# A change to a kernel

A Trainium2 kernel in Tile. Each change is traced through the code before it is run; then its result is given, and at the end why.

## The inputs

From the reference program:

~~~python
D_MODEL = 1024
BATCH = 1
SEQ = 256
DEPTH = 2
HEAD_DIM = 64
ROPE_DIM = HEAD_DIM // 4
ROPE_THETA = 500000.0
RMS_EPS = 1e-6
Q_BLOCK = 128
NEG_INF = -1e30
POS_BIG = 1e30
MOBA_HEADS = 6
MOBA_BLOCK = 256
MOBA_TOPK = 3
NSA_HEADS = 4
NSA_CMP_LEN = 32
NSA_CMP_STRIDE = 16
NSA_CMP_HIDDEN = 4 * HEAD_DIM
NSA_SLC_BLOCK = 64
NSA_SLC_TOPN = 16
NSA_WINDOW = 512
FOX_HEADS = 6
N_BRANCH = 3
MOBA_W = MOBA_HEADS * HEAD_DIM
NSA_W = NSA_HEADS * HEAD_DIM
FOX_W = FOX_HEADS * HEAD_DIM
IN_SPLITS = (MOBA_W,) * 4 + (NSA_W,) + (HEAD_DIM,) * 6 + (3 * NSA_HEADS, NSA_W) + (FOX_W,) * 3 + (FOX_HEADS, FOX_W, N_BRANCH * D_MODEL)
IN_COLS = sum(IN_SPLITS)
ATTN_SCALE = HEAD_DIM ** -0.5
kernel_name = "hybrid_moba_nsa_fox_gated"
_drawn_inputs = setup_inputs
def setup_inputs(seed: int = 0) -> dict:
    key = jax.random.key(seed)
    ks = jax.random.split(key, 16)
    f32 = jnp.float32
    def nrm(k, shape, scale):
        return jax.random.normal(k, shape, f32) * scale
    cmp_in = NSA_CMP_LEN * HEAD_DIM
    return {
        'x': nrm(ks[0], (BATCH, SEQ, D_MODEL), 1.0),
        'norm_g': 1.0 + nrm(ks[1], (DEPTH, D_MODEL), 0.02),
        'w_in': nrm(ks[2], (DEPTH, D_MODEL, IN_COLS), D_MODEL ** -0.5),
        'b_f': 3.0 + nrm(ks[3], (DEPTH, FOX_HEADS), 0.5),
        'b_gate': nrm(ks[4], (DEPTH, N_BRANCH * D_MODEL), 0.01),
        'moba_qk_g': 1.0 + nrm(ks[5], (DEPTH, 2, HEAD_DIM), 0.02),
        'nsa_q_g': 1.0 + nrm(ks[6], (DEPTH, HEAD_DIM), 0.02),
        'nsa_k_g': 1.0 + nrm(ks[7], (DEPTH, 3, HEAD_DIM), 0.02),
        'fox_qk_g': 1.0 + nrm(ks[8], (DEPTH, 2, HEAD_DIM), 0.02),
        'cmp_pe': nrm(ks[9], (DEPTH, 2, NSA_CMP_LEN, HEAD_DIM), 0.1),
        'cmp_w1': nrm(ks[10], (DEPTH, 2, cmp_in, NSA_CMP_HIDDEN), cmp_in ** -0.5),
        'cmp_w2': nrm(ks[11], (DEPTH, 2, NSA_CMP_HIDDEN, HEAD_DIM), NSA_CMP_HIDDEN ** -0.5),
        'w_up_moba': nrm(ks[12], (DEPTH, MOBA_W, D_MODEL), MOBA_W ** -0.5),
        'w_up_nsa': nrm(ks[13], (DEPTH, NSA_W, D_MODEL), NSA_W ** -0.5),
        'w_up_fox': nrm(ks[14], (DEPTH, FOX_W, D_MODEL), FOX_W ** -0.5),
        'w_out': nrm(ks[15], (DEPTH, D_MODEL, D_MODEL), D_MODEL ** -0.5),
    }
def setup_inputs(seed=0):
    import zlib
    import numpy as np
    out = dict(_drawn_inputs(seed))
    spreads = {}
    factors = {'norm_g': 6.865,
     'b_gate': 8.0,
     'moba_qk_g': 8.0,
     'nsa_q_g': 8.0,
     'nsa_k_g': 8.0,
     'fox_qk_g': 8.0,
     'cmp_pe': 4.179}
    for name, (base, spread) in spreads.items():
        noise = np.random.default_rng([zlib.crc32(name.encode()), seed]).standard_normal(out[name].shape)
        drawn = base * np.exp(spread * noise) if base else spread * noise
        out[name] = __import__('jax').numpy.asarray(drawn.astype(out[name].dtype))
    for name, factor in factors.items():
        out[name] = (out[name] * factor).astype(out[name].dtype)
    return out
~~~

## The kernel

This version passes the check below. Parts that the changes do not touch are left out, as marked.

~~~python
from contextlib import ExitStack
import numpy as np
import concourse.bass as bass
import concourse.tile as tile
from concourse import mybir
from concourse._compat import with_exitstack
F32 = mybir.dt.float32
F32R = mybir.dt.float32r
AF = mybir.ActivationFunctionType
ALU = mybir.AluOpType
AX = mybir.AxisListType
PSUM = bass.MemoryType.PSUM
S, D, L, HD = 256, 1024, 2, 64
KD = D // 128
NT = S // 128
# ... lines 16 to 18 left out
MH, NH, FH = 6, 4, 6
CL, CS, CH = 32, 16, 256
NCMP = (S - CL) // CS + 1
NEG = -1e30
BIG = 3e38
C_MQ, C_MK, C_MV, C_MZ = 0, 384, 768, 1152
C_NQ, C_KW = 1536, 2048
C_FQ, C_FK, C_FV, C_FF = 2444, 2828, 3212, 3596
C_GL = 3986
K_TRI, K_MASK, K_CMASK, K_CM01 = 0, 128, 384, 448
K_COS, K_SIN, K_CROPE, K_SEL, K_E = 512, 544, 576, 608, 640
# ... lines 30 to 54 left out
    for kv in range(2):
        for part in range(2):
# ... lines 57 to 60 left out
    return np.eye(128, dtype=np.float32), k
@with_exitstack
def trunk(ctx, tc, x, norm_g, w_in, b_f, b_gate, moba_qk_g, nsa_q_g, nsa_k_g, fox_qk_g,
# ... lines 64 to 69 stand in the diff
    wst = ctx.enter_context(tc.tile_pool(name="wst", bufs=2))
    wsp = ctx.enter_context(tc.tile_pool(name="wsp", bufs=6))
    wk = ctx.enter_context(tc.tile_pool(name="wk", bufs=2))
    sm = ctx.enter_context(tc.tile_pool(name="sm", bufs=2))
    pacc = ctx.enter_context(tc.tile_pool(name="pacc", bufs=4, space=PSUM))
# ... lines 75 to 93 left out
    zer = const.tile([128, 1], F32, name="zer")
# ... lines 95 to 101 left out
    def bcast(src, off, *dims):
        return bass.AP(tensor=src.tensor, offset=src.offset + off, ap=[list(d) for d in dims])
    def small_loads():
        nc.scalar.dma_start(tabs, tabs_d)
        for r0, src, n in ((0, moba_qk_g, 4), (4, nsa_q_g, 2), (6, nsa_k_g, 6), (12, fox_qk_g, 4)):
            nc.scalar.dma_start(grow[r0:r0 + n], bcast(src, 0, (HD, n), (0, 2), (1, HD)))
            nc.scalar.dma_start(gbc[:, r0:r0 + n, :], bcast(src, 0, (0, 128), (HD, n), (1, 16)))
        nc.scalar.dma_start(ncg, bcast(nsa_k_g, 0, (0, 16), (3 * HD, L), (1, HD)))
        nc.scalar.dma_start(bfb, bcast(b_f, 0, (0, 128), (FH, L), (1, FH)))
        nc.scalar.dma_start(per, cmp_pe.rearrange("l v i d -> i l v d"))
        nc.scalar.dma_start(w2s, cmp_w2.rearrange("l v (c p) d -> p l v c d", p=128))
# ... lines 113 to 116 left out
    def first_consts():
        pg = pat.tile([128, 512], F32, name="at")
        T.transpose(pg[:, 0:16], rows, ident[0:16, 0:16])
        V.tensor_copy(ngc, pg[:, 0:16])
    def late_consts():
        V.memset(ones1, 1.0)
        G.memset(zer, 0.0)
        pg = pat.tile([128, 512], F32, name="at")
# ... lines 125 to 133 left out
        G.tensor_copy(cpos, zer.to_broadcast([128, S]))
        G.tensor_copy(cneg, zer.to_broadcast([128, S]))
    nosync = mybir.DependencyInfo(mybir.DependencyClass.NoSync, mybir.DependencyReason.DATA)
# ... lines 137 to 183 stand in the diff
            if len(shape) == 3:
                return a.rearrange("p (a b) -> p a b", a=shape[1])[:, :, 0:shape[2]]
            return a[:, 0:shape[1]]
        v, y, a = tile_("rs_v"), tile_("rs_y"), tile_("rs_a")
        V.tensor_scalar(v, src, mul, EPS, op0=ALU.mult, op1=ALU.add)
        after(A.activation(y, v, AF.Ln), pre)
        A.activation(y, y, AF.Exp, scale=-0.5)
        V.scalar_tensor_tensor(a, v, -0.5, y, op0=ALU.mult, op1=ALU.mult)
        V.tensor_tensor(a, a, y, op=ALU.mult)
        V.scalar_tensor_tensor(dst, a, 1.5, y, op0=ALU.add, op1=ALU.mult)
    def new_T():
        return [(pgs.tile([128, KD, 128], F32R, name="hT", tag="page"),
                 pgs.tile([128, KD, 128], F32R, name="lT", tag="page")) for _ in range(NT)]
    def transpose_split(dst, k0, blocks, gains=None):
        n = len(blocks)
        h, lo = dst[0][:, k0:k0 + n, :], dst[1][:, k0:k0 + n, :]
        ps = pat.tile([128, 512], F32, name="at")
        p3 = ps[:, 0:n * 128].rearrange("p (k c) -> p k c", k=n)
        for k in range(n):
            T.transpose(p3[:, k, :], blocks[k], ident)
        if gains is not None:
            f = wk.tile([128, 4, 128], F32, name="spl")[:, 0:n]
            V.tensor_tensor(f, p3, gains[:, :, None].to_broadcast([128, n, 128]), op=ALU.mult)
            p3 = f
        A.activation(h, p3, AF.Copy)
# ... lines 209 to 237 stand in the diff
                g = gbc[:, gain_row(key, l), :]
                rt = lay.tile([128, NT, 2, 16], F32, name="rtab_" + key)
                cv = tabs[:, K_COS:K_COS + 32].rearrange("p (t c) -> p t c", t=NT)
                sv = tabs[:, K_SIN:K_SIN + 32].rearrange("p (t c) -> p t c", t=NT)
                G.tensor_tensor(rt[:, :, 0, :], cv, g[:, None, 0:16].to_broadcast([128, NT, 16]), op=ALU.mult)
                G.tensor_tensor(rt[:, :, 1, 0:8], sv[:, :, 0:8],
                                g[:, None, 8:16].to_broadcast([128, NT, 8]), op=ALU.mult)
                G.tensor_tensor(rt[:, :, 1, 8:16], sv[:, :, 8:16],
                                g[:, None, 0:8].to_broadcast([128, NT, 8]), op=ALU.mult)
                sh["rtab"][key] = rt
        def evac(ps, t, col, n, dst):
            A.activation(dst, ps[t][:, col:col + n], AF.Copy, scale=sh["r"][:, t:t + 1])
        def sumsq(ss, ps, t, col, nh, h0=0):
            sq = wk.tile([128, 384], F32, name="sq")[:, 0:nh * HD]
            A.activation(sq, ps[t][:, col:col + nh * HD], AF.Square, scale=sh["r"][:, t:t + 1])
            V.tensor_reduce(ss[:, t, h0:h0 + nh], sq.rearrange("p (h d) -> p h d", d=HD), axis=AX.X, op=ALU.add)
        def head_factors(ss, nh):
            rr = sm.tile([128, NT, 8], F32, name="rr")[:, :, 0:nh]
            rsqrt(rr, ss[:, :, 0:nh], 1.0 / HD, (128, NT, nh))
            V.tensor_tensor(rr, rr, sh["r"][:, :, None].to_broadcast([128, NT, nh]), op=ALU.mult)
            return rr
# ... lines 259 to 268 left out
        def to_cols(q, dst, t, pairs, key):
            ps = pat.tile([128, 512], F32, name="at")
            p3 = ps[:, 0:pairs * 128].rearrange("p (k c) -> p k c", k=pairs)
            qf = q.rearrange("p h d -> p (h d)")
            for k in range(pairs):
# ... lines 274 to 312 stand in the diff
            p = wk.tile([128, 384], F32, name="p")
            pt = wk.tile([128, 384], F32, name="pt")
            for t in range(NT):
                nk = 128 * (t + 1)
                sp = ps[:, t * 128:t * 128 + nk]
                qs = slice(t * 128, (t + 1) * 128)
                T.matmul(sp, qT[lo:lo + HD, h // 2, qs], kTf(lo)[:, 0:nk], start=True, stop=not bias)
                if bias:
                    r = slice(lo, lo + 38)
                    T.matmul(sp, selr[r, h:h + 1].to_broadcast([38, 128]), cneg[r, 0:nk], start=False, stop=False)
                    T.matmul(sp, cpos[r, qs], selr[r, h:h + 1].to_broadcast([38, nk]), start=False, stop=True)
                u = wk.tile([128, 256], F32, name="u")[:, 0:nk]
                nm = sm.tile([128, 1], F32, name="nm", bufs=4)
                V.tensor_tensor_reduce(out=u, in0=sp, in1=tabs[:, K_MASK + 256 - nk:K_MASK + 256],
# ... lines 327 to 356 stand in the diff
            for t in range(NT):
                o = sh["om"][t][:, 384:640].rearrange("p (h d) -> p h d", d=HD)
                g = rsum[:, t, :, None].to_broadcast([128, NH, HD])
                if first:
                    V.tensor_tensor(o, bank[:, t], g, op=ALU.mult)
                else:
                    tmp = wk.tile([128, 512], F32, name="tmp", bufs=3)
# ... lines 364 to 378 stand in the diff
            sh["kT2"] = lay.tile([128, 2, S], F32, name="kT2")
            sh["kv"] = lay.tile([128, NT, 128], F32, name="kv")
            sh["vsl"] = lay.tile([128, NT, HD], F32, name="vsl")
            ss = new_ss()
            for t in range(NT):
                evac(ps, t, 256, 128, sh["kv"][:, t, :])
                sumsq(ss, ps, t, 0, 4)
# ... lines 386 to 393 stand in the diff
            sh["ng"] = lay.tile([128, NT, 12], F32, name="ng")
            ss = new_ss()
            for t in range(NT):
                sumsq(ss, ps, t, 0, 1)
# ... lines 398 to 414 stand in the diff
            for v in range(2):
                zf = wk.tile([128, 16, 16], F32, name="zf", bufs=1)
                V.tensor_tensor(zf, ps[:, 0:S].rearrange("p (a b) -> p a b", b=16),
                                peT[:, l, v * 16:v * 16 + 16][:, None, :].to_broadcast([128, 16, 16]), op=ALU.add)
                for kv in range(2):
                    r = slice(kv * 64, kv * 64 + 64)
                    zh = Z[v][r, :, 2 * kv, :].rearrange("p o b -> p b o")
# ... lines 422 to 452 stand in the diff
                         tabs[0:63, K_SEL:K_SEL + 30], start=True, stop=True)
            hid = ps[:, 0:64].rearrange("p (c j) -> p c j", c=2)[:, :, 0:30]
            sg = sm.tile([128, 2, 30], F32, name="sg")
            hs = sm.tile([128, 2, 30], F32, name="hs")
            A.activation(sg, hid, AF.Exp, scale=-1.0)
# ... lines 458 to 463 stand in the diff
                    T.matmul(ps[0:NCMP, kv * HD:(kv + 1) * HD], hs[:, c, kv * NCMP:(kv + 1) * NCMP],
                             w2s[:, l, kv, c, :], start=c == 0, stop=c == 1)
            kc = sm.tile([16, 2, HD], F32, name="kc")[0:NCMP]
            vc = sm.tile([16, HD], F32, name="vc")[0:NCMP]
# ... lines 468 to 479 left out
            G.tensor_tensor(rb[:, :, 0:8], kc[:, :, 8:16], cr[:, None, 16:24].to_broadcast([NCMP, 2, 8]), op=ALU.mult)
            G.tensor_tensor(rb[:, :, 8:16], kc[:, :, 0:8], cr[:, None, 24:32].to_broadcast([NCMP, 2, 8]), op=ALU.mult)
            G.tensor_tensor(kc[:, :, 0:16], ra, rb, op=ALU.add)
            kcb = lay.tile([128, 2, 32], F32, name="kcb")
# ... lines 484 to 495 stand in the diff
            wc = lay.tile([128, NT, 4], F32, name="wc")
            for t in range(NT):
                ps = pat.tile([128, 512], F32, name="at")
# ... lines 499 to 502 left out
                uc = wk.tile([128, 4, 32], F32, name="uc")
# ... lines 504 to 506 left out
                V.tensor_tensor(uc, s3, cm[:, None, :].to_broadcast([128, 4, 32]), op=ALU.add)
                V.tensor_reduce(mc, uc, axis=AX.X, op=ALU.max)
                V.tensor_tensor(uc, uc, mc[:, :, None].to_broadcast([128, 4, 32]), op=ALU.subtract)
# ... lines 510 to 519 stand in the diff
        def fz_post():
            ps = sh["ps_fz"]
            xf = sm.tile([128, NT, FH], F32, name="xf")
# ... lines 523 to 538 left out
            V.tensor_scalar(y, d, 2.0 / 17, 2.0 / 15, op0=ALU.mult, op1=ALU.add)
            for m in (13, 11, 9, 7, 5, 3, 1):
                V.tensor_tensor(y, y, d, op=ALU.mult)
# ... lines 542 to 547 stand in the diff
            T.matmul(ps[0:FH, 128:256], y[:, 1, :], tri, start=False, stop=True)
            cs = sm.tile([FH, S], F32, name="cs", bufs=1)
            A.activation(cs, ps[0:FH, 0:S], AF.Copy, scale=1.0 / SCALE)
            V.tensor_copy(cpos[0:FH], cs)
            hi = cpos[0:FH].bitcast(F32)
            for r in (0, 64):
                if r:
                    A.activation(cpos[r:r + FH], hi, AF.Copy)
                V.tensor_tensor(cpos[r + 32:r + 32 + FH], cs, hi, op=ALU.subtract)
# ... lines 557 to 688 stand in the diff
    import concourse.bacc as bacc
    from concourse.bass_utils import run_bass_kernel_spmd
# ... lines 691 to 696 left out
    args = [nc.dram_tensor(n, a.shape, mybir.dt.from_np(a.dtype), kind="ExternalInput").ap()
            for n, a in arrays.items()]
    args.append(nc.dram_tensor("out_0_dram", (1, S, D), F32, kind="ExternalOutput").ap())
# ... lines 700 to 703 left out
~~~

## The check

Each version is built for the chip and then run in the instruction-level simulator with its race detector on. The run must end, and the outputs must be finite and agree with the reference within bounds. A version can fail by a data race, a semaphore race, a deadlock, NaN or inf, wrong values, a read of memory that it has not written, or a refusal by the build. The simulator fills memory that was never written with NaN and refuses most reads of bytes that still belong to an earlier tile. Tile gives a tile its slot at its first write; tiles of one tag take their slots in the order in which the code first writes them, while other ready work may be reordered; a deadlock over slots is found when the kernel is built.

## Change 1, to the kernel above

~~~diff
--- before.py
+++ after.py
@@ -64,6 +64,8 @@
           cmp_pe, cmp_w1, cmp_w2, w_up_moba, w_up_nsa, w_up_fox, w_out, ident_d, tabs_d, out):
     nc = tc.nc
     V, A, G, T = nc.vector, nc.scalar, nc.gpsimd, nc.tensor
+    HEADS, LAG_S, LAG_P = 2, 3.0, 1.2
+    ctx.enter_context(tc.manual_schedule(engines={mybir.EngineType.PE}))
     const = ctx.enter_context(tc.tile_pool(name="const", bufs=1))
     lay = ctx.enter_context(tc.tile_pool(name="lay", bufs=1))
     pgs = ctx.enter_context(tc.tile_pool(name="pgs", bufs=18))
@@ -137,47 +139,92 @@
     def after(i, others):
         for o in others:
             tc.add_manual_dep(i.ins, o.ins.name, nosync, reason="one table set after the other")
-    def stream(loads, n):
-        parts = []
-        per_tile = 1024 // n
-        for block in loads:
-            st = wst.tile([128, 2048], F32, name="st")
+    clock = [0.0]
+    running, waiting = [], []
+    def unit(gen, deps=(), lag=1.5, limit=None):
+        u = {"gen": gen, "deps": list(deps), "lag": lag, "limit": limit, "at": 0.0, "done": None}
+        waiting.append(u)
+        return u
+    def advance(u):
+        try:
+            u["at"] = clock[0] + next(u["gen"])
+        except StopIteration:
+            u["done"] = clock[0]
+            running.remove(u)
+    def tick(us):
+        clock[0] += us
+        for u in list(running):
+            if u["at"] <= clock[0]:
+                advance(u)
+        for u in list(waiting):
+            if any(d["done"] is None or d["done"] + u["lag"] > clock[0] for d in u["deps"]):
+                continue
+            if u["limit"] and sum(r["limit"] is not None for r in running) >= u["limit"]:
+                continue
+            waiting.remove(u)
+            running.append(u)
+            advance(u)
+    def finish(*us):
+        while any(u["done"] is None for u in us):
+            tick(0.25)
+    AHEAD = 6
+    tiles = []
+    used = [0]
+    def chunk(blocks, n):
+        out_ = []
+        for block in blocks:
             kk = max(b for _, b, _ in block)
-            v = st[:, 0:kk * n].rearrange("p (k n) -> p k n", n=n)
-            for a, b, src in block:
+            st = {"block": block, "n": n, "kk": kk}
+            m = 1024 // n
+            for k in range(0, kk, m):
+                w_ = {"st": st, "k": k, "m": min(m, kk - k), "at": len(tiles)}
+                tiles.append(w_)
+                out_ += [(w_, i) for i in range(w_["m"])]
+        return out_
+    def split(w_):
+        st = w_["st"]
+        n, kk = st["n"], st["kk"]
+        if "t" not in st:
+            st["t"] = wst.tile([128, 2048], F32, name="st")
+            v = st["t"][:, 0:kk * n].rearrange("p (k n) -> p k n", n=n)
+            for a, b, src in st["block"]:
                 if isinstance(src, tuple):
                     for r, s_ in src:
                         nc.sync.dma_start(v[r, a:b], s_)
                 else:
                     nc.sync.dma_start(v[:, a:b], src)
-            for k in range(0, kk, per_tile):
-                m = min(per_tile, kk - k)
-                sv = st[:, k * n:(k + m) * n]
-                wh = wsp.tile([128, 1024], F32R, name="wh")
-                wl = wsp.tile([128, 1024], F32R, name="wl")
-                h, lo = wh[:, 0:m * n], wl[:, 0:m * n]
-                A.activation(h, sv, AF.Copy)
-                V.tensor_tensor(lo, sv, h.bitcast(F32), op=ALU.subtract)
-                for i in range(m):
-                    parts.append((h[:, i * n:(i + 1) * n], lo[:, i * n:(i + 1) * n]))
-        return parts
+        c = w_["m"] * n
+        sv = st["t"][:, w_["k"] * n:w_["k"] * n + c]
+        wh = wsp.tile([128, 1024], F32R, name="wh")
+        wl = wsp.tile([128, 1024], F32R, name="wl")
+        w_["h"], w_["l"] = wh[:, 0:c], wl[:, 0:c]
+        A.activation(w_["h"], sv, AF.Copy)
+        V.tensor_tensor(w_["l"], sv, w_["h"].bitcast(F32), op=ALU.subtract)
+    def part(p):
+        w_, i = p
+        while used[0] < min(w_["at"] + AHEAD, len(tiles)):
+            split(tiles[used[0]])
+            used[0] += 1
+        n = w_["st"]["n"]
+        return w_["h"][:, i * n:(i + 1) * n], w_["l"][:, i * n:(i + 1) * n]
     def rows_of(w, k0, k1, c0, n):
         return w[k0 * 128:k1 * 128, c0:c0 + n].rearrange("(k p) n -> p k n", p=128)
-    def stream_cols(w, c0, n):
-        return lambda: stream([[(0, 4, rows_of(w, 0, 4, c0, n))], [(0, 4, rows_of(w, 4, 8, c0, n))]], n)
+    def cols(w, c0, n):
+        return chunk([[(0, 4, rows_of(w, 0, 4, c0, n))], [(0, 4, rows_of(w, 4, 8, c0, n))]], n)
     def mm3(ps, sh, sl, wh, wl, first, last):
         T.matmul(ps, sh, wh, start=first, stop=False)
         T.matmul(ps, sh, wl, start=False, stop=False)
         T.matmul(ps, sl, wh, start=False, stop=last)
     def new_acc():
         return [pacc.tile([128, 512], F32, name="acc") for _ in range(NT)]
-    def dense(ps, act, parts, n, k0=0, t_outer=False):
-        last = len(parts) - 1
-        order = [(i, t) for t in range(NT) for i in range(last + 1)] if t_outer else \
-            [(i, t) for i in range(last + 1) for t in range(NT)]
-        for i, t in order:
-            h, lo = parts[i]
-            mm3(ps[t][:, 0:n], act[t][0][:, k0 + i, :], act[t][1][:, k0 + i, :], h, lo, i == 0, i == last)
+    def dense(ps, act, parts, n, ks=None, order=None):
+        ks = list(ks if ks is not None else range(len(parts)))
+        for i, t in order or [(i, t) for i in range(len(parts)) for t in range(NT)]:
+            h, lo = part(parts[i])
+            k = ks[i]
+            mm3(ps[t][:, 0:n], act[t][0][:, k, :], act[t][1][:, k, :], h, lo, i == 0, i == len(parts) - 1)
+            if order or t == NT - 1:
+                tick(3 * n * 0.00042 * (1 if order else NT))
     def rsqrt(dst, src, mul, shape, pre=()):
         def tile_(nm):
             a = sm.tile([128, 16], F32, name=nm)[0:shape[0]]
@@ -209,29 +256,29 @@
         V.tensor_tensor(lo, p3, h.bitcast(F32), op=ALU.subtract)
     def blocks_of(a, k0, n):
         return [a[:, k * 128:(k + 1) * 128] for k in range(k0, k0 + n)]
-    steps = []
-    state = {"sigs": [], "pre": None}
+    state = {"sigs": []}
     def layer(l):
         w = w_in[l]
         sh = {}
         exps, sigs = [], []
-        def add(load, mm, soon=(), then=()):
-            steps.append((load, list(soon), list(then), mm))
+        def begin():
+            sh["pre"] = A.preload_act_table_set("natural_log_exp_and_others")
+            after(sh["pre"], state["sigs"])
+            sh["om"] = [pgs.tile([128, D], F32, name=f"om{i}", tag="page") for i in range(NT)]
+            sh["ssq"] = sm.tile([128, NT], F32, name="ssq")
+            sh["hT"] = new_T()
+            sh["z"] = [pgs.tile([128, D], F32, name=f"z{t}", tag="page") for t in range(NT)]
         def start(t):
-            if t == 0:
-                sh["pre"] = A.preload_act_table_set("natural_log_exp_and_others")
-                after(sh["pre"], state["sigs"])
-                sh["om"] = [pgs.tile([128, D], F32, name=f"om{i}", tag="page") for i in range(NT)]
-                sh["ssq"] = sm.tile([128, NT], F32, name="ssq")
-                sh["hT"] = new_T()
+            if l:
+                yield 1.2
             for g in range(2):
                 transpose_split(sh["hT"][t], g * 4, blocks_of(xs[t], g * 4, 4),
                                 ngc[:, l * KD + g * 4:l * KD + g * 4 + 4])
+                yield 0.1
             A.activation(sh["om"][t], xs[t], AF.Square, accum_out=sh["ssq"][:, t:t + 1])
         def start_r():
             sh["r"] = lay.tile([128, NT], F32, name="rt")
             rsqrt(sh["r"], sh["ssq"], 1.0 / D, (128, NT), [sh["pre"]])
-            sh["z"] = [pgs.tile([128, D], F32, name=f"z{t}", tag="page") for t in range(NT)]
         def rope_tables():
             sh["rtab"] = {}
             for key in ("nq", "ns", "nw", "mq", "mk"):
@@ -274,39 +321,44 @@
                 T.transpose(p3[:, k, :], qf[:, k * 128:(k + 1) * 128], ident)
             gr = gain_row(key, l)
             A.activation(dst[:, :, t * 128:(t + 1) * 128], p3, AF.Copy, scale=gcol[:, gr:gr + 1])
-        def heads_to_cols(ps, rr, col, nh, key, dst):
-            for t in range(NT):
-                q = wk.tile([128, 6, HD], F32, name="qn")[:, 0:nh]
+        def heads_scaled(ps, rr, col, nh, key):
+            res = []
+            for t in range(NT):
+                q = wk.tile([128, 6, HD], F32, name="qn", bufs=4)[:, 0:nh]
+                res.append(q)
                 V.tensor_tensor(q, ps[t][:, col:col + nh * HD].rearrange("p (h d) -> p h d", d=HD),
                                 rr[:, t, 0:nh][:, :, None].to_broadcast([128, nh, HD]), op=ALU.mult)
                 if key in sh["rtab"]:
                     rope(q, key, t, nh)
-                to_cols(q, dst[:, 0:nh // 2], t, nh // 2, key)
-        def shared_key(ps, col, rr, i, key, which):
-            for t in range(NT):
-                q = wk.tile([128, 6, HD], F32, name="qn")[:, 0:2]
+            return res
+        def shared_scaled(ps, col, rr, i, key):
+            res = []
+            for t in range(NT):
+                q = wk.tile([128, 6, HD], F32, name="qn", bufs=4)[:, 0:2]
+                res.append(q)
                 V.tensor_scalar(q, ps[t][:, col:col + HD][:, None, :].to_broadcast([128, 2, HD]),
                                 rr[:, t, i:i + 1], None, op0=ALU.mult)
                 rope(q, key, t, 2)
-                to_cols(q, sh["kT2"][:, which:which + 1], t, 1, key)
+            return res
         def new_ss():
             return sm.tile([128, NT, 8], F32, name="ss")
         def qk_post(key):
-            def run():
-                ps = sh["ps_" + key]
-                sh["T_" + key] = pgs.tile([128, 3, S], F32, name="qkT", tag="page")
-                ss = new_ss()
-                for t in range(NT):
-                    sumsq(ss, ps, t, 0, 6)
-                heads_to_cols(ps, head_factors(ss, 6), 0, 6, key, sh["T_" + key])
-            return run
+            ps = sh["ps_" + key]
+            sh["T_" + key] = pgs.tile([128, 3, S], F32, name="qkT", tag="page")
+            ss = new_ss()
+            for t in range(NT):
+                sumsq(ss, ps, t, 0, 6)
+            qs = heads_scaled(ps, head_factors(ss, 6), 0, 6, key)
+            yield 6.0
+            for t in range(NT):
+                to_cols(qs[t], sh["T_" + key], t, 3, key)
+                yield 0.2
         def v_post(key):
-            def run():
-                ps = sh["ps_" + key]
-                sh[key] = pgs.tile([128, NT, 384], F32, name="v", tag="page")
-                for t in range(NT):
-                    evac(ps, t, 0, 384, sh[key][:, t, :])
-            return run
+            ps = sh["ps_" + key]
+            sh[key] = pgs.tile([128, NT, 384], F32, name="v", tag="page")
+            for t in range(NT):
+                evac(ps, t, 0, 384, sh[key][:, t, :])
+            yield 0
         def attend(qT, kTf, vf, h, bank, hb, rsum, bias=False):
             lo = (h % 2) * HD
             ps = pat.tile([128, 512], F32, name="at")
@@ -327,30 +379,40 @@
                                        scale=-SCALE, scalar=BIG, op0=ALU.add, op1=ALU.min, accum_out=nm)
                 exps.append(A.activation(p[:, t * 128:t * 128 + nk], u, AF.Exp, bias=nm, scale=-1.0,
                                          accum_out=rsum[:, t, hb:hb + 1]))
+            yield LAG_S
             pts = pat.tile([128, 512], F32, name="at")
             for s in range(3):
                 T.transpose(pts[:, s * 128:(s + 1) * 128], p[:, s * 128:(s + 1) * 128], ident)
             V.tensor_copy(pt, pts[:, 0:384])
+            yield LAG_P
             T.matmul(bank[:, 0, hb, :], pt[:, 0:128], vf(0), start=True, stop=True)
             T.matmul(bank[:, 1, hb, :], pt[:, 128:256], vf(0), start=True, stop=False)
             T.matmul(bank[:, 1, hb, :], pt[:, 256:384], vf(1), start=False, stop=True)
         def new_bank(nh):
             b = po.tile([128, 512], F32, name="o")
             return b[:, 0:NT * nh * HD].rearrange("p (t h d) -> p t h d", t=NT, h=nh)
-        def heads3(q, k, v, g, zc, bias):
-            def run():
-                bank = new_bank(3)
-                rsum = sm.tile([128, NT, 4], F32, name="rsum")[:, :, 0:3]
-                kT, vv = sh["T_" + k], sh[v]
-                for h3 in range(3):
-                    h = g * 3 + h3
-                    attend(sh["T_" + q], lambda lo: kT[lo:lo + HD, h // 2, :],
-                           lambda kt: vv[:, kt, h * HD:(h + 1) * HD], h, bank, h3, rsum, bias)
+        def group(nh, head, close, deps):
+            g = {}
+            def run(i):
+                if i == 0:
+                    g["bank"] = new_bank(nh)
+                    g["rsum"] = sm.tile([128, NT, 4], F32, name="rsum")[:, :, 0:nh]
+                yield from head(i, g["bank"], g["rsum"])
+                g["n"] = g.get("n", 0) + 1
+                if g["n"] == nh:
+                    close(g["bank"], g["rsum"])
+            return [unit(run(i), deps, 1.5, HEADS) for i in range(nh)]
+        def heads3(q, k, v, g, zc, bias, deps):
+            def head(h3, bank, rsum):
+                h = g * 3 + h3
+                return attend(sh["T_" + q], lambda lo: sh["T_" + k][lo:lo + HD, h // 2, :],
+                              lambda kt: sh[v][:, kt, h * HD:(h + 1) * HD], h, bank, h3, rsum, bias)
+            def close(bank, rsum):
                 V.reciprocal(rsum, rsum)
                 for t in range(NT):
                     V.tensor_tensor(sh["om"][t][:, zc + g * 192:zc + g * 192 + 192].rearrange("p (h d) -> p h d", d=HD),
                                     bank[:, t], rsum[:, t, :, None].to_broadcast([128, 3, HD]), op=ALU.mult)
-            return run
+            return group(3, head, close, deps)
         def gated(bank, rsum, b, first=False):
             V.reciprocal(rsum, rsum)
             V.tensor_tensor(rsum, rsum, sh["ng"].rearrange("p t (h b) -> p t h b", b=3)[:, :, :, b], op=ALU.mult)
@@ -364,15 +426,11 @@
                     o1 = tmp[:, 0:256].rearrange("p (h d) -> p h d", d=HD)
                     V.tensor_tensor(o1, bank[:, t], g, op=ALU.mult)
                     G.tensor_tensor(o, o, o1, op=ALU.add)
-        def nsa_heads(b, v):
-            def run():
-                bank = new_bank(4)
-                rsum = sm.tile([128, NT, 4], F32, name="rsum")
-                for h in range(NH):
-                    attend(sh["nqT"], lambda lo: sh["kT2"][lo:lo + HD, b, :], lambda kt: sh[v][:, kt, :],
-                           h, bank, h, rsum)
-                gated(bank, rsum, b + 1, b == 0)
-            return run
+        def nsa_heads(b, v, deps):
+            def head(h, bank, rsum):
+                return attend(sh["nqT"], lambda lo: sh["kT2"][lo:lo + HD, b, :], lambda kt: sh[v][:, kt, :],
+                              h, bank, h, rsum)
+            return group(4, head, lambda bank, rsum: gated(bank, rsum, b + 1, b == 0), deps)
         def post_a():
             ps = sh["ps_a"]
             sh["nqT"] = lay.tile([128, 2, S], F32, name="nqT")
@@ -386,8 +444,15 @@
                 sumsq(ss, ps, t, 384, 1, h0=4)
                 evac(ps, t, 448, HD, sh["vsl"][:, t, :])
             rr = head_factors(ss, 5)
-            heads_to_cols(ps, rr, 0, 4, "nq", sh["nqT"])
-            shared_key(ps, 384, rr, 4, "ns", 0)
+            qs = heads_scaled(ps, rr, 0, 4, "nq")
+            ks = shared_scaled(ps, 384, rr, 4, "ns")
+            yield 7.0
+            for t in range(NT):
+                to_cols(qs[t], sh["nqT"], t, 2, "nq")
+                yield 0.2
+            for t in range(NT):
+                to_cols(ks[t], sh["kT2"][:, 0:1], t, 1, "ns")
+                yield 0.2
         def post_b():
             ps = sh["ps_b"]
             sh["vw"] = lay.tile([128, NT, HD], F32, name="vw")
@@ -398,17 +463,18 @@
                 evac(ps, t, 64, HD, sh["vw"][:, t, :])
                 evac(ps, t, 128, 12, sh["ng"][:, t, :])
                 evac(ps, t, 140, 256, sh["z"][t][:, 384:640])
-            shared_key(ps, 0, head_factors(ss, 1), 0, "nw", 1)
+            ks = shared_scaled(ps, 0, head_factors(ss, 1), 0, "nw")
             ng = sh["ng"]
             A.activation(ng, ng, AF.Exp, scale=-1.0)
             V.tensor_scalar(ng, ng, 1.0, None, op0=ALU.add)
             V.reciprocal(ng, ng)
+            yield 5.0
+            for t in range(NT):
+                to_cols(ks[t], sh["kT2"][:, 1:2], t, 1, "nw")
+                yield 0.2
         def cmp_tokens():
-            Z = [pgs.tile([128, 16, 4, 16], F32R, name=f"Z{v}", tag="page") for v in range(2)]
-            for v in range(2):
-                for r, k in ((slice(0, 64), 2), (slice(64, 128), 0)):
-                    G.tensor_copy(Z[v][r, :, k:k + 2, :],
-                                  zer[r][:, :, None, None].to_broadcast([64, 16, 2, 16]))
+            Z = sh["Z"]
+            yield 0
             ps = pat.tile([128, 512], F32, name="at")
             for t in range(NT):
                 T.transpose(ps[:, t * 128:(t + 1) * 128], sh["kv"][:, t, :], ident)
@@ -422,31 +488,34 @@
                     zl = Z[v][r, :, 2 * kv + 1, :].rearrange("p o b -> p b o")
                     A.activation(zh, zf[r], AF.Copy)
                     V.tensor_tensor(zl, zf[r], zh.bitcast(F32), op=ALU.subtract)
-            sh["Z"] = Z
-        def load_w1(c):
-            def run():
-                blocks = []
-                for i in (2 * c, 2 * c + 1):
-                    src = tuple((slice(kv * 64, kv * 64 + 64),
-                                 cmp_w1[l, kv, i * 8 * HD:(i + 1) * 8 * HD, :].rearrange("(i d) n -> d i n", d=HD))
-                                for kv in range(2))
-                    blocks.append([(0, 8, src)])
-                return stream(blocks, CH)
-            return run
-        def mm_w1(c):
-            def run(parts):
-                if c == 0:
-                    sh["U"] = pacc.tile([128, 512], F32, name="acc")
-                U = sh["U"][0:63, 0:CH]
-                for j, (h, lo) in enumerate(parts):
-                    i = c * 16 + j
-                    st = sh["Z"][c][:, j].rearrange("p k b -> p (k b)")[:, c:c + 63]
-                    T.matmul(U, st, h, start=i == 0, stop=False)
-                    T.matmul(U, st, lo, start=False, stop=i == CL - 1)
-            return run
+        def cmp_zeros():
+            sh["Z"] = [pgs.tile([128, 16, 4, 16], F32R, name=f"Z{v}", tag="page") for v in range(2)]
+            for z_ in sh["Z"]:
+                for r, k in ((slice(0, 64), 2), (slice(64, 128), 0)):
+                    G.tensor_copy(z_[r, :, k:k + 2, :], zer[r][:, :, None, None].to_broadcast([64, 16, 2, 16]))
+        def load_w1():
+            blocks = []
+            for i in range(4):
+                src = tuple((slice(kv * 64, kv * 64 + 64),
+                             cmp_w1[l, kv, i * 8 * HD:(i + 1) * 8 * HD, :].rearrange("(i d) n -> d i n", d=HD))
+                            for kv in range(2))
+                blocks.append([(0, 8, src)])
+            return chunk(blocks, CH)
+        def mm_w1(parts):
+            sh["U"] = pacc.tile([128, 512], F32, name="acc")
+            U = sh["U"][0:63, 0:CH]
+            for i in range(CL):
+                h, lo = part(parts[i])
+                c, j = divmod(i, 16)
+                st = sh["Z"][c][:, j].rearrange("p k b -> p (k b)")[:, c:c + 63]
+                T.matmul(U, st, h, start=i == 0, stop=False)
+                T.matmul(U, st, lo, start=False, stop=i == CL - 1)
+                if i % 4 == 3:
+                    tick(8 * 0.125)
         def cmp_post():
             Us = wk.tile([64, CH], F32, name="zf", bufs=1)
             A.activation(Us[0:63], sh["U"][0:63, 0:CH], AF.Copy)
+            yield 1.0
             ps = pat.tile([128, 512], F32, name="at")
             for c in range(2):
                 T.matmul(ps[:, c * 32:c * 32 + 30], Us[0:63, c * 128:(c + 1) * 128],
@@ -458,6 +527,7 @@
             V.tensor_scalar(sg, sg, 1.0, None, op0=ALU.add)
             V.reciprocal(sg, sg)
             V.tensor_tensor(hs, hid, sg, op=ALU.mult)
+            yield 3.0
             ps = pat.tile([128, 512], F32, name="at")
             for kv in range(2):
                 for c in range(2):
@@ -484,12 +554,13 @@
             vcb = lay.tile([128, 4, HD], F32, name="vcb")
             G.memset(kcb, 0.0)
             G.memset(vcb, 0.0)
+            for h in range(4):
+                A.activation(vcb[32 * h:32 * h + NCMP, h, :], vc, AF.Copy)
+            yield 6.0
             ps = pat.tile([128, 512], F32, name="at")
             T.transpose(ps[:, 0:NCMP], kc.rearrange("p a d -> p (a d)"), ident[0:NCMP, 0:NCMP])
             for a in range(2):
                 V.tensor_copy(kcb[a * 64:a * 64 + 64, a, 0:NCMP], ps[a * 64:a * 64 + 64, 0:NCMP])
-            for h in range(4):
-                A.activation(vcb[32 * h:32 * h + NCMP, h, :], vc, AF.Copy)
             sh["kcb"], sh["vcb"] = kcb, vcb
         def cmp_heads():
             bank = new_bank(4)
@@ -510,10 +581,12 @@
                 exps.append(A.activation(uc, uc, AF.Exp, scale=SCALE))
                 V.tensor_reduce(wc[:, t, :], uc, axis=AX.X, op=ALU.add)
                 V.tensor_tensor(uc, uc, c1[:, None, :].to_broadcast([128, 4, 32]), op=ALU.mult)
+                yield 3.0
                 pt = pat.tile([128, 512], F32, name="at")
                 T.transpose(pt[:, 0:128], uc.rearrange("p h j -> p (h j)"), ident)
                 pc = wk.tile([128, 128], F32, name="pc")
                 V.tensor_copy(pc, pt[:, 0:128])
+                yield LAG_P
                 T.matmul(bank[:, t].rearrange("p h d -> p (h d)"), pc, sh["vcb"].rearrange("p h d -> p (h d)"),
                          start=True, stop=True)
             gated(bank, wc, 0)
@@ -542,6 +615,7 @@
                 V.tensor_scalar(y, y, 2.0 / m, None, op0=ALU.add)
             V.tensor_tensor(y, y, e, op=ALU.mult)
             V.tensor_tensor(y, mn, y, op=ALU.subtract)
+            yield 8.0
             ps = pat.tile([128, 512], F32, name="at")
             T.matmul(ps[0:FH, 0:128], y[:, 0, :], tri, start=True, stop=True)
             T.matmul(ps[0:FH, 128:256], y[:, 0, :], ones1, start=True, stop=False)
@@ -557,132 +631,191 @@
                 A.activation(cneg[r:r + FH], hi, AF.Copy, scale=-1.0)
                 V.tensor_tensor(cneg[r + 32:r + 32 + FH], hi, cs, op=ALU.subtract)
         def load_gl(c):
-            ld = stream_cols(w, C_GL + c * 512, 512)
-            def run():
-                bg = wk.tile([128, 512], F32, name="tmp", bufs=3)
-                nc.sync.dma_start(bg, bcast(b_gate, l * 3 * D + c * 512, (0, 128), (1, 512)))
-                sh["bg", c] = bg
-                return ld()
-            return run
-        def mm_gl(c):
-            def run(parts):
+            return cols(w, C_GL + c * 512, 512)
+        def mm_gl(c, parts):
+            bg = wk.tile([128, 512], F32, name="tmp", bufs=3)
+            nc.sync.dma_start(bg, bcast(b_gate, l * 3 * D + c * 512, (0, 128), (1, 512)))
+            ps = new_acc()
+            dense(ps, sh["hT"], parts, 512)
+            b, n = divmod(c, 2)
+            if c == 0:
+                sh["gl"] = [[None] * 3 for _ in range(NT)]
+            for t in range(NT):
+                if n == 0:
+                    sh["gl"][t][b] = pgs.tile([128, D], F32, name=f"gl{t}", tag="page")
+                V.scalar_tensor_tensor(sh["gl"][t][b][:, n * 512:(n + 1) * 512], ps[t],
+                                       sh["r"][:, t:t + 1], bg, op0=ALU.mult, op1=ALU.add)
+        def gate_out(c):
+            if c == 0:
+                sh["oT"] = new_T()
+            for t in range(NT):
+                s_ = wk.tile([128, 512], F32, name="tmp", bufs=3)
+                zc = sh["z"][t][:, c * 512:(c + 1) * 512]
+                oc = sh["om"][t][:, c * 512:(c + 1) * 512]
+                i = A.activation(s_, zc, AF.Sigmoid)
+                after(i, exps)
+                sigs.append(i)
+                G.tensor_tensor(zc, zc, s_, op=ALU.mult)
+                V.tensor_tensor(oc, oc, zc, op=ALU.mult)
+            yield 5.0
+            for t in range(NT):
+                transpose_split(sh["oT"][t], c * 4, blocks_of(sh["om"][t], c * 4, 4))
+                yield 0.2
+        def gate_sig(b):
+            for t in range(NT):
+                i = A.activation(sh["gl"][t][b], sh["gl"][t][b], AF.Sigmoid)
+                after(i, exps)
+                sigs.append(i)
+            yield 0
+        def load_up(n):
+            c = n * 512
+            return chunk([
+                [(0, 3, rows_of(w_up_moba[l], 0, 3, c, 512)), (3, 4, rows_of(w_up_nsa[l], 0, 1, c, 512))],
+                [(0, 1, rows_of(w_up_nsa[l], 1, 2, c, 512)), (1, 4, rows_of(w_up_fox[l], 0, 3, c, 512))]], 512)
+        def mm_up(n, parts):
+            if n == 0:
+                sh["mg"] = [pgs.tile([128, D], F32, name=f"mg{t}", tag="page") for t in range(NT)]
+                sh["mT"] = new_T()
+            for b, (k0, k1) in enumerate(((0, 3), (3, 5), (5, 8))):
                 ps = new_acc()
-                dense(ps, sh["hT"], parts, 512)
-                b, n = divmod(c, 2)
-                if c == 0:
-                    sh["gl"] = [[None] * 3 for _ in range(NT)]
+                dense(ps, sh["oT"], parts[k0:k1], 512, range(k0, k1))
                 for t in range(NT):
-                    if n == 0:
-                        sh["gl"][t][b] = pgs.tile([128, D], F32, name=f"gl{t}", tag="page")
-                    V.scalar_tensor_tensor(sh["gl"][t][b][:, n * 512:(n + 1) * 512], ps[t],
-                                           sh["r"][:, t:t + 1], sh["bg", c], op0=ALU.mult, op1=ALU.add)
-            return run
-        def gate_out(c):
-            def run():
-                if c == 0:
-                    sh["oT"] = new_T()
+                    g = sh["gl"][t][b][:, n * 512:(n + 1) * 512]
+                    m = sh["mg"][t][:, n * 512:(n + 1) * 512]
+                    if b == 0:
+                        V.tensor_tensor(m, ps[t], g, op=ALU.mult)
+                    else:
+                        tmp = wk.tile([128, 512], F32, name="tmp", bufs=3)
+                        V.tensor_tensor(tmp, ps[t], g, op=ALU.mult)
+                        (G if b == 1 else V).tensor_tensor(m, m, tmp, op=ALU.add)
+        def merged_T(n):
+            yield 3.0
+            for t in range(NT):
+                transpose_split(sh["mT"][t], n * 4, blocks_of(sh["mg"][t], n * 4, 4))
+                yield 0.2
+        def load_out():
+            wo = w_out[l]
+            return [chunk([[(0, 4, rows_of(wo, 4 * kh, 4 * kh + 4, n * 512, 512))]], 512)
+                    for kh in range(2) for n in range(2)]
+        def mm_out(parts, between):
+            acc = [new_acc() for _ in range(2)]
+            def steps(kh, n, t):
+                for i in range(4):
+                    h, lo = part(parts[kh * 2 + n][i])
+                    k = kh * 4 + i
+                    mm3(acc[n][t], sh["mT"][t][0][:, k, :], sh["mT"][t][1][:, k, :], h, lo, k == 0, k == KD - 1)
+                    tick(3 * 0.215)
+            for n in range(2):
                 for t in range(NT):
-                    s_ = wk.tile([128, 512], F32, name="tmp", bufs=3)
-                    zc = sh["z"][t][:, c * 512:(c + 1) * 512]
-                    oc = sh["om"][t][:, c * 512:(c + 1) * 512]
-                    i = A.activation(s_, zc, AF.Sigmoid)
-                    after(i, exps)
-                    sigs.append(i)
-                    G.tensor_tensor(zc, zc, s_, op=ALU.mult)
-                    V.tensor_tensor(oc, oc, zc, op=ALU.mult)
-                    transpose_split(sh["oT"][t], c * 4, blocks_of(sh["om"][t], c * 4, 4))
-            return run
-        def gate_sig(b):
-            def run():
-                for t in range(NT):
-                    i = A.activation(sh["gl"][t][b], sh["gl"][t][b], AF.Sigmoid)
-                    after(i, exps)
-                    sigs.append(i)
-            return run
-        def load_up(n):
-            def run():
-                c = n * 512
-                return stream([
-                    [(0, 3, rows_of(w_up_moba[l], 0, 3, c, 512)), (3, 4, rows_of(w_up_nsa[l], 0, 1, c, 512))],
-                    [(0, 1, rows_of(w_up_nsa[l], 1, 2, c, 512)), (1, 4, rows_of(w_up_fox[l], 0, 3, c, 512))]], 512)
-            return run
-        def mm_up(n):
-            def run(parts):
-                if n == 0:
-                    sh["mg"] = [pgs.tile([128, D], F32, name=f"mg{t}", tag="page") for t in range(NT)]
-                    sh["mT"] = new_T()
-                for b, (k0, k1) in enumerate(((0, 3), (3, 5), (5, 8))):
-                    ps = new_acc()
-                    dense(ps, sh["oT"], parts[k0:k1], 512, k0)
-                    for t in range(NT):
-                        g = sh["gl"][t][b][:, n * 512:(n + 1) * 512]
-                        m = sh["mg"][t][:, n * 512:(n + 1) * 512]
-                        if b == 0:
-                            V.tensor_tensor(m, ps[t], g, op=ALU.mult)
-                        else:
-                            tmp = wk.tile([128, 512], F32, name="tmp", bufs=3)
-                            V.tensor_tensor(tmp, ps[t], g, op=ALU.mult)
-                            (G if b == 1 else V).tensor_tensor(m, m, tmp, op=ALU.add)
-                for t in range(NT):
-                    transpose_split(sh["mT"][t], n * 4, blocks_of(sh["mg"][t], n * 4, 4))
-            return run
-        def mm_out(n):
-            def run(parts):
-                ps = new_acc()
-                dense(ps, sh["mT"], parts, 512, t_outer=n == 1)
-                for t in range(NT):
+                    steps(0, n, t)
+            for t in range(NT):
+                for n in range(2):
+                    steps(1, n, t)
                     xn = xs[t][:, n * 512:(n + 1) * 512]
-                    V.tensor_tensor(xn, xn, ps[t], op=ALU.add)
+                    V.tensor_tensor(xn, xn, acc[n][t], op=ALU.add)
                     if l == L - 1:
                         nc.sync.dma_start(out[0, t * 128:(t + 1) * 128, n * 512:(n + 1) * 512], xn)
-                if n == 1:
-                    state["sigs"] = sigs
-            return run
-        def proj(name, c0, n, soon=(), then=()):
-            def mm(parts):
-                sh["ps_" + name] = new_acc()
-                dense(sh["ps_" + name], sh["hT"], parts, n)
-            add(stream_cols(w, c0, n), mm, soon, then)
+                between(t)
+        def proj(name, c0, n):
+            parts = cols(w, c0, n)
+            def mm(starts=None):
+                ps = sh["ps_" + name] = new_acc()
+                if starts is None:
+                    dense(ps, sh["hT"], parts, n)
+                else:
+                    for t in range(NT):
+                        finish(starts[t])
+                        dense(ps, sh["hT"], parts, n, order=[(i, t) for i in range(KD)])
+            return mm
         def z_post():
             for t in range(NT):
                 evac(sh["ps_mz"], t, 0, 384, sh["z"][t][:, 0:384])
-        first = [lambda: start(0), lambda: start(1), start_r]
-        if l == 0:
-            first = [first_consts] + first + [small_loads, late_consts]
-        first.append(rope_tables)
-        proj("a", C_NQ, 512, first)
-        proj("mv", C_MV, 384, [post_a])
-        proj("b", C_KW, 396, [v_post("mv")])
-        add(load_w1(0), mm_w1(0), [cmp_tokens, post_b])
-        add(load_w1(1), mm_w1(1))
-        proj("mq", C_MQ, 384, [], [nsa_heads(0, "vsl")])
-        proj("mz", C_MZ, 384, [qk_post("mq"), cmp_post], [cmp_heads])
-        proj("mk", C_MK, 384, [z_post], [nsa_heads(1, "vw")])
-        proj("fv", C_FV, 384, [qk_post("mk")])
-        proj("fq", C_FQ, 384, [v_post("fv")], [heads3("mq", "mk", "mv", 0, 0, False)])
-        proj("fz", C_FF, 390, [qk_post("fq")], [heads3("mq", "mk", "mv", 1, 0, False)])
-        proj("fk", C_FK, 384, [fz_post])
-        add(load_gl(0), mm_gl(0), [qk_post("fk")])
-        add(load_gl(1), mm_gl(1), [], [heads3("fq", "fk", "fv", 0, 640, True)])
-        add(load_gl(2), mm_gl(2), [], [heads3("fq", "fk", "fv", 1, 640, True)])
-        add(load_gl(3), mm_gl(3))
-        add(load_gl(4), mm_gl(4), [], [gate_out(0), gate_sig(0)])
-        add(load_gl(5), mm_gl(5), [], [gate_out(1), gate_sig(1)])
-        add(load_up(0), mm_up(0), [], [gate_sig(2)])
-        add(load_up(1), mm_up(1))
-        add(stream_cols(w_out[l], 0, 512), mm_out(0))
-        add(stream_cols(w_out[l], 512, 512), mm_out(1))
+            yield 0
+        mm = {}
+        def queue_loads():
+            for name, c0, n in (("a", C_NQ, 512), ("mv", C_MV, 384), ("b", C_KW, 396)):
+                mm[name] = proj(name, c0, n)
+            sh["w1"] = load_w1()
+            for name, c0, n in (("mq", C_MQ, 384), ("mz", C_MZ, 384), ("mk", C_MK, 384),
+                                ("fv", C_FV, 384), ("fq", C_FQ, 384), ("fz", C_FF, 390), ("fk", C_FK, 384)):
+                mm[name] = proj(name, c0, n)
+            sh["gls"] = [load_gl(c) for c in range(6)]
+            sh["ups"] = [load_up(n) for n in range(2)]
+            sh["outs"] = load_out()
+        def run(starts, following):
+            mm["a"](starts)
+            start_r()
+            if l == 0:
+                small_loads()
+                late_consts()
+            rope_tables()
+            cmp_zeros()
+            ua = unit(post_a())
+            mm["mv"]()
+            uv = unit(v_post("mv"))
+            uz = unit(cmp_tokens(), [ua])
+            mm["b"]()
+            ub = unit(post_b())
+            finish(uz)
+            mm_w1(sh["w1"])
+            uc = unit(cmp_post())
+            hs = nsa_heads(0, "vsl", [ua])
+            mm["mq"]()
+            uq = unit(qk_post("mq"))
+            h2 = nsa_heads(1, "vw", [ua, ub] + hs)
+            mm["mz"]()
+            unit(z_post())
+            hc = unit(cmp_heads(), [uc, ua] + hs, 1.5, HEADS)
+            mm["mk"]()
+            uk = unit(qk_post("mk"))
+            hm = heads3("mq", "mk", "mv", 0, 0, False, [uq, uk, uv])
+            hm += heads3("mq", "mk", "mv", 1, 0, False, [uq, uk, uv])
+            mm["fv"]()
+            uv = unit(v_post("fv"))
+            mm["fq"]()
+            uq = unit(qk_post("fq"))
+            mm["fz"]()
+            uf = unit(fz_post())
+            mm["fk"]()
+            uk = unit(qk_post("fk"))
+            hf = heads3("fq", "fk", "fv", 0, 640, True, [uq, uk, uv, uf])
+            hf += heads3("fq", "fk", "fv", 1, 640, True, [uq, uk, uv, uf])
+            every = hs + h2 + [hc] + hm + hf
+            for c in range(4):
+                mm_gl(c, sh["gls"][c])
+            finish(*every)
+            g0, g1 = unit(gate_out(0)), unit(gate_out(1))
+            unit(gate_sig(0))
+            mm_gl(4, sh["gls"][4])
+            unit(gate_sig(1))
+            mm_gl(5, sh["gls"][5])
+            unit(gate_sig(2))
+            finish(g0, g1)
+            mm_up(0, sh["ups"][0])
+            m0 = unit(merged_T(0))
+            mm_up(1, sh["ups"][1])
+            m1 = unit(merged_T(1))
+            finish(m0)
+            state["sigs"] = sigs
+            mm_out(sh["outs"], following)
+            finish(m1)
+        return {"queue": queue_loads, "begin": begin, "start": start, "run": run}
+    layers = [layer(l) for l in range(L)]
+    for ly in layers:
+        ly["queue"]()
+    first_consts()
+    starts = []
+    def start(ly, t):
+        if t == 0:
+            ly["begin"]()
+        starts.append(unit(ly["start"](t)))
+    for t in range(NT):
+        start(layers[0], t)
     for l in range(L):
-        layer(l)
-    parts = steps[0][0]()
-    for i, (_, soon, then, mm) in enumerate(steps):
-        for f in soon:
-            f()
-        nxt = steps[i + 1][0]() if i + 1 < len(steps) else None
-        for f in then:
-            f()
-        mm(parts)
-        parts = nxt
+        now = list(starts)
+        starts.clear()
+        nxt = layers[l + 1] if l + 1 < L else None
+        layers[l]["run"](now, lambda t: nxt and start(nxt, t))
 _INS = ['x', 'norm_g', 'w_in', 'b_f', 'b_gate', 'moba_qk_g', 'nsa_q_g', 'nsa_k_g', 'fox_qk_g',
         'cmp_pe', 'cmp_w1', 'cmp_w2', 'w_up_moba', 'w_up_nsa', 'w_up_fox', 'w_out']
 def kernel(**inputs):
~~~

### Trace

1. Inventory, in diff order.
 - `manual_schedule(engines={PE})`: TensorE keeps code order; adds HEADS, LAG_S and LAG_P.
 - `unit/tick/finish`: a trace-time clock that interleaves generators.
 - `chunk/split/part`: lazy weight splits, AHEAD=6 against `wsp` bufs=6 and `wst` bufs=2.
 - `dense`: `ks`, `order`, ticks.
 - `begin/start`: `z` pages are now requested in `begin`.
 - `qn` bufs go from 2 to 4; the transposes come after a yield.
 - `attend` yields twice; `group` shares one `o` bank and one `rsum`.
 - `post_a/b`, `cmp_*`, `fz_post`: yields added, `vcb` copies moved earlier.
 - `mm_gl`: the `bg` DMA is issued at the matmul. `gate_out`: the transposes are delayed.
 - `mm_out`: four open accumulators, with the next layer's start overlapped.
 - The driver is replaced.

2. Weight slots. Does a split overwrite parts still to be read? In projection a with `order=[(i, t) for i in range(KD)]`, t=0 uses tiles 0..3. At tile 3 `used` reaches 9, so tiles 6, 7 and 8 have been traced, and they need the slots of tiles 0..2, which t=1 still reads. A tile is released only after all its accessors, so tile 6's `A.activation` waits for t=1's matmuls on tile 0. Those need `start(1)`'s copies, which use other tags, and ready work on ScalarE may go ahead. There is no cycle. `st` number 3 (tiles 6, 7) stays held, but t=1 does not need it.

3. Middle and last trips. `load_w1`: n=256, m=4, four blocks, 8 tiles; `divmod(i, 16)` gives the old c and j. `mm_up`: parts 0..2, 3..4 and 5..7 cross tiles in increasing order. `mm_out`: 8 tiles; at tile 7 tiles up to 12 are split, and tile 10 waits for tile 4's t=1 use, which depends on nothing later. `queue_loads` lists a, mv, b, w1, mq, mz, mk, fv, fq, fz, fk, gl, up, out, and `run` consumes them in that order.

4. Accumulators, 4 slots. a takes 0,1; mv 2,3; b 0,1; U 2; mq 3,0; mz 1,2; mk 3,0. Can TensorE reach a reuse whose reader is traced behind it? b reuses a's slots, and `post_a` reads all of `ps_a` before `yield 7.0`, at mv's first tick. mq reuses one of b's slots; `post_b` is traced in `finish(uz)` or at a `mm_w1` tick. mz reuses U; `cmp_post` copies U at mq's first tick. The later projections repeat this one tick in. In fz, reads in hidden lines fall before `yield 8.0`. `mm_out` opens four banks, one group in each, with `k == 0` to `k == KD - 1`; no `first_mm` there clears another group's bits, the bank-wide clearing the Trainium skill describes on its PSUM page.

5. `at` tiles. Every printed `at` tile is written and evacuated between yields: sp before LAG_S, pts before LAG_P, and `hid` before `yield 3.0`. None stays held over later TensorE work. The evacuation of `kc` lies in hidden lines and is not judged.

6. The `o` bank; its buffer count is hidden. Would even one slot do? With mq starting at 0 and ticks near 0.97 µs: hs0,1 start at 0.97 and end at 6.78; hs2,3 end at 12.58; h2 starts at 14.5, and its last pair ends near 26.1. hc starts there, first writes its bank near 31.9, and closes near 37.8. mk ends near 23.2, so `qk_post("mk")` ends near 32.9; hm0 starts near 34.9 and writes its bank near 40.7, after hc's close. Heads within a group finish in start order, and `close` runs in the same advance as the last matmuls. One slot therefore suffices.

7. `p`, `pt` and `rsum` have two buffers each. At most two limited units run, each holding one `p` and one `pt`; hc uses neither. At most two groups overlap, so `rsum` fits.

8. `qn`, 4 slots. `post_a` holds 2+2. It starts in mv, resumes during b, and its transposes precede `post_b`'s tiles in the code. At most two `qk_post` units hold 4. No cycle forms.

9. `tmp`, 3 slots, looked dangerous. In `mm_gl(4)` bg is held until after dense. g0 and g1 both start at the first tick, with four `s_` tiles, and their transposes come about 5 µs later, still inside dense(4). If the third `s_` needed bg's slot, TensorE would block itself. Slots come from a free pool, and the g0 `s_` tiles are freed by the GpSimd `zc` multiply without TensorE. Two slots circulate, which breaks the suspected cycle.

10. Pages, 18. om 2, hT 4, z 2, mv, mq, mk, fv, fq, fk = 14; gl b=0 gives 16, b=1 gives 18. `finish(*every)` then frees the six attention pages: 12 + gl 2 + oT 4 = 18. In `mm_up`: gl 6, oT 4, mg 2, mT 4 = 16. Layer 1's eight pages come after gl and oT are last read. Z (2) lives while only 8+1 others do.

11. Names before reads. `gate_sig(2)` is traced at the first tick of `mm_up(0)`, before b=2 reads it. `merged_T(1)` starts at `mm_out`'s first tick and resumes near 3.6 µs; the kh=0 half runs 16 × 0.645 = 10.3 µs, so mT k=4..7 is written before kh=1 reads it. `merged_T(0)` ends inside `mm_up(1)`. `start_r` follows `finish(starts[t])` for both t, so `ssq` is complete. `zer` is set in `late_consts` before `cmp_zeros`. `ng` is written before `post_b`'s yield, ahead of the first `gated`. `kcb` exists once uc is done. The `vcb` copies still follow `G.memset(vcb, 0.0)`.

12. Layer boundary. `between(t)` follows both `xn` adds of that t, so layer 1's `start(t)` reads new rows. `state["sigs"] = sigs` precedes `mm_out`, so the preload's edges exist. Every Sigmoid follows `finish(*every)`, so `exps` is complete.

13. Python and space. No generator calls `tick`, so none is re-entered. `running.remove(u)` compares `gen` first, and these differ. Closures bind h per call. `qn` grows by 2 × 1536 B; hidden lines prevent a total. The `manual_schedule` call cannot be checked from the printed lines.

14. Weighing. No fault followed to a failure. The riskiest access is the `tmp` allocation in `gate_out` under in-order TensorE, closed by free-pool slots released through `G.tensor_tensor(zc, zc, s_, ...)`. The likeliest unseen failure would be a slot deadlock at build. The forecast is a pass.

Verdict before the run: it passes the check (chance of passing: 77 in 100).

### Result

The version passed the check.

## Why change 1 passed

A near version was refused by the build:

~~~text
ValueError: {'st': {'block': [(0, 4, AP(tensor=DRamTensorHandle(name='in_w_in_dram', shape=VecI64([2, 1024, 7058]), dtype=dt.float32, base_partition=0, manual_sbuf_range=None, manual_base_name=None, donated_from=None), offset=1536, ap=[[7058, 128], [903424, 4], [1, 512]], const_val=None, runtime_checks=(), dep_tracking_offset=None))], 'n': 512, 'kk': 4, 't': AP(tensor=Tile(name='st_163', shape=VecI64([128, 2048]), dtype=dt.float32, base_partition=0, manual_sbuf_range=None, manual_base_name=None, donated_from=None), offset=0, ap=[[2048, 128], [1, 2048]], const_val=None, runtime_checks=(), dep_tracking_offset=None)}, 'k': 0, 'm': 2, 'h': AP(tensor=Tile(name='wh_165', shape=VecI64([128, 1024]), [cut]
~~~

From that version to this one:

~~~diff
--- before.py
+++ after.py
@@ -170,5 +170,5 @@
     AHEAD = 6
     tiles = []
-    used = [0, 0]
+    used = [0]
     def chunk(blocks, n):
         out_ = []
@@ -178,5 +178,5 @@
             m = 1024 // n
             for k in range(0, kk, m):
-                w_ = {"st": st, "k": k, "m": min(m, kk - k)}
+                w_ = {"st": st, "k": k, "m": min(m, kk - k), "at": len(tiles)}
                 tiles.append(w_)
                 out_ += [(w_, i) for i in range(w_["m"])]
@@ -203,9 +203,7 @@
     def part(p):
         w_, i = p
-        at = tiles.index(w_, used[0])
-        used[0] = at
-        while used[1] < min(at + AHEAD, len(tiles)):
-            split(tiles[used[1]])
-            used[1] += 1
+        while used[0] < min(w_["at"] + AHEAD, len(tiles)):
+            split(tiles[used[0]])
+            used[0] += 1
         n = w_["st"]["n"]
         return w_["h"][:, i * n:(i + 1) * n], w_["l"][:, i * n:(i + 1) * n]
~~~

The place that could most easily have broken is the weight lookup when a loop comes back to an earlier tile. Projection a runs `order=[(i, t) for i in range(KD)]` for t=0 and then again for t=1. Its eight parts lie in tiles 0..3, so t=1 starts at tile 0 after t=0 ended at tile 3.

In this version `part` reads the fixed index `w_["at"]`. At tile 3 the counter `used[0]` has reached 9. Back at tile 0 the test is 9 < 6, so nothing is split again and the stored `w_["h"]` and `w_["l"]` are returned.

The near version ran `at = tiles.index(w_, used[0])` and `used[0] = at`. After t=0 the search starts at 3, and tile 0 is not found from there. The message names that tile: offset 1536 is `C_NQ`, `'k'` is 0, and `'t'` and `'h'` are already set, so it had been split earlier. `mm_out`, which also returns to earlier tiles, would have met the same search (not run).

The deciding rule comes from the code and the message: a search that only moves forward cannot serve a loop that goes back.

On a chip. No chip run of this version is shown, and a pass in the simulator leaves that open.

The trace in hindsight. The forecast was right. Step 2 came nearest to the deciding place: it ran t=0 over tiles 0..3, counted `used` to 9 and followed t=1 back to tile 0. It tested only the slots, not the lookup in `part`, where the near version failed.

Step 11 is false in one number: "resumes near 3.6 µs". The unit starts at 0.645, becomes due at 3.645 and resumes on the sixth tick, at 3.87; that is still before 10.32.

The result settles the build doubts of steps 13 and 14: `manual_schedule` is accepted, space suffices and no slot deadlock arises. It also settles the `tmp` doubt of step 9. Step 5 left the hidden evacuation of `kc` unjudged, and step 6 met a hidden buffer count that it covered by assuming one slot.

To carry over. When a change makes weight splits lazy behind a look-ahead counter, run the lookup through every loop that revisits earlier tiles, and check that a tile's position is not searched for from a counter that moves only forward; only the count of splits done may be such a counter, as `used[0]` is here.
